# A change to a kernel

A Trainium2 kernel in Tile. Each change is traced through the code before it is run; then its result is given, and at the end why.

## The inputs

From the reference program:

~~~python
D_MODEL = 1024
BATCH = 1
SEQ = 1024
DEPTH = 2
EPS = 1e-6
ROPE_THETA = 10000.0
MASK_VALUE = -1e30
DN_HEADS = 4
DN_DK = 128
DN_DV = 128
DN_CONV = 4
DN_CHUNK = 64
SC_CHANNELS = 512
SC_CONV = 3
HG_HEADS = 4
HG_DK = 128
HG_DV = 128
HG_CHUNK = 64
SWA_PATTERNS = ((128, 1), (512, 4), (2048, 16))
SWA_HEADS = 4
SWA_DH = 128
FFN_HIDDEN = -(-8 * D_MODEL // (3 * 256)) * 256
DN_W = DN_HEADS * DN_DK
DN_VW = DN_HEADS * DN_DV
AB_SPLITS = (2 * DN_W + DN_VW, DN_VW, DN_HEADS, DN_HEADS, SC_CHANNELS, SC_CHANNELS, SC_CHANNELS)
AB_IN = sum(AB_SPLITS)
AB_OUT = DN_VW + SC_CHANNELS
HG_W = HG_HEADS * HG_DK
HG_VW = HG_HEADS * HG_DV
SWA_W = len(SWA_PATTERNS) * SWA_HEADS * SWA_DH
CD_SPLITS = (HG_W, HG_W, HG_VW, HG_VW, SWA_W, SWA_W, SWA_W)
CD_IN = sum(CD_SPLITS)
CD_OUT = HG_VW + SWA_HEADS * SWA_DH
N_EVEN = (DEPTH + 1) // 2
N_ODD = DEPTH // 2
kernel_name = 'hybrid_deltanet_shortconv_hgrn2_dilated_swa'
_drawn_inputs = setup_inputs
def setup_inputs(seed: int = 0) -> dict:
    key = jax.random.key(seed)
    keys = iter(jax.random.split(key, 24))
    f32 = jnp.float32
    def dense(shape, fan_in):
        return jax.random.normal(next(keys), shape, f32) * (fan_in ** -0.5)
    def gain(shape):
        return 1.0 + 0.02 * jax.random.normal(next(keys), shape, f32)
    x = jax.random.normal(next(keys), (BATCH, SEQ, D_MODEL), f32)
    norm_mix_g = gain((DEPTH, D_MODEL))
    norm_ffn_g = gain((DEPTH, D_MODEL))
    norm_final_g = gain((D_MODEL,))
    ab_w_in = dense((N_EVEN, D_MODEL, AB_IN), D_MODEL)
    dn_conv_w = dense((N_EVEN, DN_CONV, 2 * DN_W + DN_VW), DN_CONV)
    dn_a_log = jnp.log(jax.random.uniform(next(keys), (N_EVEN, DN_HEADS), f32, 1.0, 16.0))
    dt = jnp.exp(jax.random.uniform(next(keys), (N_EVEN, DN_HEADS), f32, math.log(1e-3), math.log(1e-1)))
    dn_dt_bias = dt + jnp.log(-jnp.expm1(-dt))
    dn_norm_g = gain((N_EVEN, DN_DV))
    sc_conv_w = dense((N_EVEN, SC_CONV, SC_CHANNELS), SC_CONV)
    ab_w_out = dense((N_EVEN, AB_OUT, D_MODEL), AB_OUT)
    cd_w_in = dense((N_ODD, D_MODEL, CD_IN), D_MODEL)
    hg_lower_bounds = 0.1 * jax.random.normal(next(keys), (N_ODD, HG_W), f32)
    hg_norm_g = gain((N_ODD, HG_DV))
    cd_w_out = dense((N_ODD, CD_OUT, D_MODEL), CD_OUT)
    ffn_w_gate = dense((DEPTH, D_MODEL, FFN_HIDDEN), D_MODEL)
    ffn_w_up = dense((DEPTH, D_MODEL, FFN_HIDDEN), D_MODEL)
    ffn_w_down = dense((DEPTH, FFN_HIDDEN, D_MODEL), FFN_HIDDEN)
    return {'x': x, 'norm_mix_g': norm_mix_g, 'norm_ffn_g': norm_ffn_g, 'norm_final_g': norm_final_g,
            'ab_w_in': ab_w_in, 'dn_conv_w': dn_conv_w, 'dn_a_log': dn_a_log, 'dn_dt_bias': dn_dt_bias,
            'dn_norm_g': dn_norm_g, 'sc_conv_w': sc_conv_w, 'ab_w_out': ab_w_out,
            'cd_w_in': cd_w_in, 'hg_lower_bounds': hg_lower_bounds, 'hg_norm_g': hg_norm_g,
            'cd_w_out': cd_w_out, 'ffn_w_gate': ffn_w_gate, 'ffn_w_up': ffn_w_up, 'ffn_w_down': ffn_w_down}
def setup_inputs(seed=0):
    import zlib
    import numpy as np
    out = dict(_drawn_inputs(seed))
    spreads = {}
    factors = {'norm_ffn_g': 3.262, 'norm_final_g': 2.998, 'dn_norm_g': 7.178, 'hg_norm_g': 8.0}
    for name, (base, spread) in spreads.items():
        noise = np.random.default_rng([zlib.crc32(name.encode()), seed]).standard_normal(out[name].shape)
        drawn = base * np.exp(spread * noise) if base else spread * noise
        out[name] = jnp.asarray(drawn.astype(out[name].dtype))
    for name, factor in factors.items():
        out[name] = (out[name] * factor).astype(out[name].dtype)
    return out
~~~

## The kernel

This version passes the check below. Parts that the changes do not touch are left out, as marked.

~~~python
from contextlib import ExitStack
import numpy as np
import concourse.bass as bass
import concourse.tile as tile
from concourse import mybir
from concourse._compat import with_exitstack
F32 = mybir.dt.float32
F32R = mybir.dt.float32r
I32 = mybir.dt.int32
AF = mybir.ActivationFunctionType
ALU = mybir.AluOpType
PSUM = bass.MemoryType.PSUM
# ... lines 13 to 17 left out
KT = DM // P
NH = 2
HT = 512
# ... lines 21 to 24 left out
KH = KT // 2
# ... lines 26 to 29 left out
R_MIX, R_FFN, R_FIN, R_CONV, R_SC, R_DNG, R_HGG, R_LB, R_ADT, R_END = 0, 16, 32, 40, 88, 100, 101, 102, 106, 114
# ... lines 31 to 41 left out
def hybrid_trunk_kernel(ctx: ExitStack, tc: tile.TileContext, x_t, w_all, w_down, w_ba, vecs, c_f, c_i, c_rope, out):
    nc = tc.nc
    V, S, G, T = nc.vector, nc.scalar, nc.gpsimd, nc.tensor
# ... lines 45 to 53 left out
    ring = ctx.enter_context(pool("ring", side="right"))
# ... lines 55 to 80 left out
        return ring.tile([P, 2, DM], F32R, tag="w", name="w", bufs=4)
# ... lines 82 to 85 left out
            raw = ring.tile([P, DM], F32, tag="raw", name="raw", bufs=2)
# ... lines 87 to 106 left out
    def hk(hn, z, k):
        return hn[k // KH][z][:, k % KH, :]
    def proj(w, hn, order=range(KT), o=None, first=True, last=True, late=False):
# ... lines 110 to 112 left out
    def quarter(pool_=None, name="hn"):
        p, n = (hnp, 8) if pool_ is None else (pool_, 6)
        return tuple(p.tile([P, KH, HT], F32R, tag="hn", name=name + "hl"[z], bufs=n) for z in range(2))
    hd = [[dr.tile([P, KT, HT], F32, name=f"hd{j}{i}") for i in range(NH)] for j in range(3)]
    cat = [[dr.tile([KT, P, HT], F32, name=f"cat{i}{j}") for j in range(NH)] for i in range(2)]
    class Trunk:
# ... lines 119 to 126 left out
        def begin(self, half, src, ds=range(KT)):
            self.h[half] = [self.hp.tile([P, KH, HT], F32, tag=f"h{half}{i}", name=f"h{half}{i}", bufs=1)
# ... lines 129 to 133 left out
        def at(self, half, d):
            return self.h[half][d // KH][:, d % KH, :]
# ... lines 136 to 150 left out
        def sums(self, half, cols=ALL, ahead=0):
# ... lines 152 to 187 left out
        def spread(self, r):
            n = r.shape[1]
            pb = psm()[:, 0:n * P]
            for j in range(n):
                T.transpose(pb[:, j * P:(j + 1) * P], r[:, j:j + 1].to_broadcast([P, P]), ident)
            return pb
        def save(self, half, d, dst):
            dma(dst[:, d, :], self.at(half, d))
        def scale(self, half, row, pb, ks=range(KT)):
            for k in ks:
                h = self.at(half, k)
                V.scalar_tensor_tensor(h, h, vec[:, row + k:row + k + 1], pb, op0=MULT, op1=MULT)
        def norm(self, half, row, dg=None):
            pb = self.spread(self.rms(half) if dg is None else dg)
            hn = [quarter(), quarter()]
            for k in range(KT):
                self.scale(half, row, pb, (k,))
# ... lines 205 to 209 left out
    def norm_first(tr, row, dg):
        pb = tr.spread(dg)
        b11, b21 = quarter(), quarter()
        for i, q in enumerate((b11, b21)):
            for k in (0, 2):
                tr.scale(0, row, pb, range(i * KH + k, i * KH + k + 2))
                splits(q, tr.h[0][i], ((k, k + 2),))
        return b11, b21
    class Up:
        def __init__(self, layer, left):
# ... lines 220 to 225 left out
            self.x, self.y, self.z, self.u2, self.g1, self.c22 = {}, {}, {}, {}, {}, {}
# ... lines 227 to 230 left out
        def raw(self, kind, f, spare=False):
            t = self.left.tile([P, DM], F32, tag="spare", name="raw", bufs=1) if spare else \
                ring.tile([P, DM], F32, tag="raw", name="raw", bufs=2)
            dma(t, self.source(kind, f))
            return t
# ... lines 236 to 248 left out
        def named(self, f, u, left, right):
            v = u.rearrange("p z (k c) -> p z k c", k=KT)
            for i, n in enumerate((left, right)):
                if n:
                    self.units[f][n] = tuple(v[:, z, i * KH:(i + 1) * KH] for z in range(2))
# ... lines 254 to 269 left out
        def prod(self, o, f, name, b, first=True, last=True, ks=range(KH), late=False):
# ... lines 271 to 298 left out
        def p6(self, f, t2):
            self.prod(self.x[f], f, "s2", t2, first=False)
            s = self.u2[f] = self.kept(f < 3, "u2")
# ... lines 302 to 317 left out
        def end12(self, f, b22):
# ... lines 319 to 322 left out
            V.tensor_tensor(h, self.u2.pop(f), z, op=ADD)
# ... lines 324 to 370 left out
        def run(self, tr, row, b11, b21, hx, close, left, right):
            E = mybir.EngineType
            with tc.manual_schedule(engines={E.PE, E.DVE, E.Activation, E.Pool}):
                b22, t3, t4 = self.turn(tr, row, b11, b21, hx, close, left, right)
# ... lines 375 to 426 left out
        def last_pair(self, b11, b21, b22, t1, t2, t3, t4, hx):
# ... lines 428 to 430 left out
                return self.left.tile([P, DM], F32, tag="spare", name="raw", bufs=1)
# ... lines 432 to 434 left out
                return ring.tile([P, DM], F32, tag="raw", name="raw", bufs=2)
# ... lines 436 to 439 left out
            def operand(p=None):
                raw, n = raws.pop(0)
                q = (p or hnp).tile([P, KH, HT], F32R, tag="hn", name="hidq", bufs=6 if p else 8)
# ... lines 443 to 496 left out
        def turn(self, tr, row, b11, b21, hx, close, left, right):
            def sub(eng, dst, x, y):
                eng.tensor_tensor(dst, x, y, op=SUB)
            xa = hx.tile([P, 2, DM], F32, tag="hn", name="xa", bufs=6)
            xu = hx.tile([P, 2, DM], F32R, tag="hn", name="xu", bufs=6)
            for i, kind in enumerate("gu"):
                dma(xa[:, i, :], self.source(kind, 1))
            ga, sa = xa[:, 0, :], xa[:, 1, :]
            w2 = self.raw("g", 2, True)
            u0, g0 = (ring.tile([P, DM], F32, tag="raw", name="raw", bufs=2) for _ in range(2))
            dma(g0, self.source("g", 0))
            dma(u0, self.source("u", 0))
            V.tensor_tensor(sa[:, HT:], sa[:, :HT], sa[:, HT:], op=ADD)
            sub(V, sa[:, :HT], sa[:, HT:], ga[:, :HT])
            split(xu[:, 0, :], xu[:, 1, :], sa)
            self.named(1, xu, "s2", "s1")
            self.part_a(0, g0)
            self.part_a(1, ga)
            self.part_a(2, w2)
            s = self.sums(g0, u0)
            sub(G, u0[:, :HT], g0[:, :HT], u0[:, :HT])
            sub(G, g0[:, HT:], g0[:, HT:], s[:, :HT])
            low = self.prepared(0, s, "s2", "s1")
            self.p1(0, b11)
            low()
# ... lines 522 to 526 left out
            pb = tr.spread(dg)
# ... lines 528 to 533 left out
            (a0, b0), (a1, b1) = tr.h[0], tr.h[1]
# ... lines 535 to 538 left out
            def comb(t, dst, x, y, between=lambda: None):
                for c in (lo, hi):
                    sub(V, dst[:, c, :], x[:, c, :], y[:, c, :])
# ... lines 542 to 547 left out
            def rest(t, src):
                for c in (lo, hi):
                    sub(V, t[1][:, c, :], src[:, c, :], t[0][:, c, :].bitcast(F32))
            tr.scale(1, row, pb, (0,))
            g = [self.snap(0)]
            low = self.prepared(0, u0, "s3", "a22")
            s = self.left.tile([P, DM], F32, tag="s", name="ws", bufs=1)
            sub(G, s[:, HT:], ga[:, HT:], sa[:, :HT])
            tr.scale(1, row, pb, (1, 2, 3))
            comb(t1, a0, a1, a0)
            low()
            u1 = self.raw("u", 1)
            tr.scale(1, row, pb, range(KH, KT))
            low = self.prepared(0, g0, None, "s4")
            low()
            u2 = self.raw("u", 2)
            sub(G, u1[:, :HT], ga[:, :HT], u1[:, :HT])
            rest(t1, a0)
# ... lines 566 to 568 left out
            comb(t2, a0, b1, a0)
            rest(t2, a0)
# ... lines 571 to 573 left out
            V.tensor_tensor(sa[:, HT:], u2[:, :HT], u2[:, HT:], op=ADD)
            sub(V, sa[:, :HT], sa[:, HT:], w2[:, :HT])
            low = self.prepared(2, sa, "s2", "s1")
            sub(G, w2[:, HT:], w2[:, HT:], sa[:, :HT])
            sub(G, u2[:, :HT], w2[:, :HT], u2[:, :HT])
            self.p6(0, t2)
            comb(t3, a1, b1, a1, low)
            self.p6(1, t2)
            rest(t3, a1)
            self.p5(2, t1, psg())
            low = self.prepared(1, u1, "s3", "a22")
            self.p6(2, t2)
            comb(t4, b0, b0, a0, low)
            rest(t4, b0)
            rest(b22, b1)
# ... lines 589 to 602 left out
            low = self.prepared(1, s, None, "s4", us[0])
            low()
            low = self.prepared(2, u2, "s3", "a22", us[1])
            low()
            self.add11(2, g[2])
            self.part(2, w2, None, "s4")
            a, b = self.raw("g", 3), self.raw("u", 3)
            low = self.prepared(3, a, "a11", "a12")
            self.end(0, t4, b22)
            low()
# ... lines 613 to 617 left out
    class Local(Up):
        def __init__(self, left):
# ... lines 620 to 622 left out
            self.b12 = dr.tile([P, KH, HT], F32, name="b12")
            self.units = {f: {} for f in range(len(PAIRS) + 1)}
            self.x, self.y, self.z, self.u2, self.g1, self.c22 = {}, {}, {}, {}, {}, {}
# ... lines 626 to 648 left out
        def silu2(self, f, half, d, x):
            th = self.right.tile([P, HT], F32, tag="sw", name="th", bufs=2)
            S.activation(th, x, AF.Tanh, scale=0.5)
# ... lines 652 to 665 left out
        def decay(self, f, step):
# ... lines 667 to 679 left out
            elif step == 2:
                S.activation(x, x, AF.Exp, scale=-1.0)
            elif step == 3:
                y, c = self.scratch("dy"), self.right.tile([P, HT], F32, tag="c", name="c", bufs=2)
                self.decays[u] += [y, c]
                S.activation(c, x, AF.Ln, scale=self.lb[:, h:h + 1], bias=1.0)
                S.activation(y, x, AF.Ln, scale=1.0, bias=1.0)
            else:
# ... lines 688 to 690 left out
                elif step == 5:
                    S.activation(y, y, AF.Exp, scale=-1.0)
# ... lines 693 to 759 left out
        def add12(self, f):
            h, z = self.u2.pop(f), self.z[f]
# ... lines 762 to 771 left out
        def run(self, tr, row, b11, b21, hx, close, left, right):
# ... lines 773 to 775 left out
            with tc.manual_schedule(engines=engines):
                b22, t3, t4 = self.turn(tr, row, b11, b21, hx, close, left, right)
# ... lines 778 to 798 left out
            n = f + 1
            self.p1(f, b11, True)
            self.copy22(f - 1)
            self.decay(f - 1, 2)
            self.decay(f - 1, 3)
            if not last:
                an = self.raw("g", n, n % 3 == 1)
            else:
                raws = [self.left.tile([P, DM], F32, tag="spare", name="raw", bufs=1),
                        ring.tile([P, DM], F32, tag="raw", name="raw", bufs=2)]
                for raw, j in zip(raws, (8, 9)):
                    dma(raw, w_all[W_AT["cd", j]])
            self.add22(f - 1)
            self.decay(f - 1, 4)
            self.part_b(f, self.s)
            self.sums_late(self.a, self.b, self.s)
            self.p2(f, b21, psm())
            g = self.snap(f)
            self.rope22(f - 1)
            self.decay(f - 1, 5)
            self.decay(f, 0)
            self.end21(f - 1, t4)
            self.add11(f)
            self.part_c(f, self.b)
            self.rope11(f)
            self.decay(f, 1)
            self.end12(f - 1, b22)
            self.p6(f, t2)
            self.rope21(f - 1)
            self.part_d(f, self.a)
            self.decay(f - 1, 6)
            if not last:
                bn = self.raw("u", n, n % 3 == 2)
            self.add12(f - 1)
            if not last:
                self.part_a(n, an)
            self.decay(f - 1, 7)
            self.store()
            self.p5(f, t1, psg())
            if last:
                self.lead_w = [unit(), unit()]
                split(self.lead_w[0][:, 0, :], self.lead_w[0][:, 1, :], raws[0])
                self.lead_raw = raws[1]
            self.rope12(f - 1)
            if not last:
                self.s = self.sums(an, bn)
                self.a, self.b = an, bn
            else:
                self.back = [ring.tile([P, DM], F32, tag="raw", name="raw", bufs=2) for _ in range(2)]
                for i, raw in enumerate(self.back):
                    dma(raw.rearrange("p (k t) -> p k t", k=2), self.b12[:, 2 * i:2 * i + 2, :])
            if f == 3:
                self.bounds()
            self.store()
            self.p7(f, t3)
        def early(self, hx):
            def sub(eng, dst, x, y):
                eng.tensor_tensor(dst, x, y, op=SUB)
            xa = hx.tile([P, 2, DM], F32, tag="hn", name="xa", bufs=6)
            xu = hx.tile([P, 2, DM], F32R, tag="hn", name="xu", bufs=6)
            u0, g0 = (ring.tile([P, DM], F32, tag="raw", name="raw", bufs=2) for _ in range(2))
            dma(g0, self.source("g", 0))
            for i, kind in enumerate("gu"):
                dma(xa[:, i, :], self.source(kind, 1))
            dma(u0, self.source("u", 0))
            w2 = self.raw("g", 2, True)
            ga, sa = xa[:, 0, :], xa[:, 1, :]
            self.part_a(0, g0)
            low1 = self.prepared(1, ga, "a11", "a12")
            V.tensor_tensor(sa[:, HT:], sa[:, :HT], sa[:, HT:], op=ADD)
            sub(V, sa[:, :HT], sa[:, HT:], ga[:, :HT])
            split(xu[:, 0, :], xu[:, 1, :], sa)
            self.named(1, xu, "s2", "s1")
            low2 = self.prepared(2, w2, "a11", "a12")
            s = self.sums(g0, u0)
            sub(G, u0[:, :HT], g0[:, :HT], u0[:, :HT])
            sub(G, g0[:, HT:], g0[:, HT:], s[:, :HT])
            low = self.prepared(0, s, "s2", "s1")
            self.begun = ga, sa, w2, u0, g0, (low1, low, low2)
        def turn(self, tr, row, b11, b21, hx, close, left, right):
# ... lines 879 to 894 stand in the diff
            self.p2(2, b21, psm())
            tr.short.close()
            self.snaps = left("snaps")
            (a0, b0), (a1, b1) = tr.h[0], tr.h[1]
            lo, hi = slice(0, 2), slice(2, 4)
            t1, b22 = quarter(name="t1"), quarter(name="b22")
            t2, t3, t4 = quarter(hx, "t2"), quarter(hx, "t3"), quarter(hx, "t4")
            self.t12 = t1, t2
            def comb(t, dst, x, y, between=lambda: None):
                for c in (lo, hi):
                    sub(V, dst[:, c, :], x[:, c, :], y[:, c, :])
                    high(t, dst, (c,))
                    if c is lo:
                        between()
            def high(t, src, cs=(lo, hi)):
                for c in cs:
                    S.copy(t[0][:, c, :], src[:, c, :])
            def rest(t, src):
                for c in (lo, hi):
                    sub(V, t[1][:, c, :], src[:, c, :], t[0][:, c, :].bitcast(F32))
            g = [self.snap(0)]
# ... lines 916 to 937 stand in the diff
            high(b22, b1)
# ... lines 939 to 954 stand in the diff
            self.right = right("local")
            us = self.take()
            self.right.tile([P, 8], F32, name="pad")
            self.lb, self.omlb = (self.right.tile([P, 4], F32, name=n) for n in ("lb", "omlb"))
            self.lbe = self.right.tile([P, 8], F32, name="lbe")
            self.rmask = self.right.tile([P, HT], F32, name="rmask")
            self.table = self.right.tile([P, 2, T_LEN], F32, name="rope")
            dma(self.table, c_rope)
            dma(self.rmask, c_f[:, C_RM:C_END])
            self.p7(0, t3)
            self.copy22(0)
            self.add22(0)
# ... lines 967 to 972 stand in the diff
            self.add11(2)
            a = self.raw("g", 3)
            self.end21(0, t4)
            self.rope21(0)
            self.part(2, u2, "s3", "a22")
            b = self.raw("u", 3)
            self.end12(0, b22)
            self.add12(0)
            self.part(2, w2, None, "s4")
            self.end21(1, t4)
            self.rope21(1)
            self.part(3, a, "a11", "a12")
            self.end12(1, b22)
            self.add12(1)
            self.s = self.sums(a, b)
            while self.stores or self.adds:
                self.flush()
            self.p7(2, t3)
            self.a, self.b = a, b
            return b22, t3, t4
    def down(layer, up, tr, hx, hr, src, step, after):
        NK = NF // 2
        places = iter("hhxxxx" "hhhhxx" "hhxxxx" "hhhhxx" "hhxxxx" "xxhhhh")
        x = [up.bank, psm(), psm(), psm()]
        z = [psg(), psg(), psu(), psu()]
        def weights(src, n):
            w = unit()
            raw = ring.tile([P, DM], F32, tag="raw", name="raw", bufs=2)
            dma(raw[:, 0:n], src)
            split(w[:, 0, 0:n], w[:, 1, 0:n], raw[:, 0:n])
            return w
        def operand(src, i):
            n = min(2, NK - 2 * i)
            p, b = (hx, 6) if next(places) == "x" else (hnp, 8)
            q = p.tile([P, KH, HT], F32R, tag="hn", name="hidq", bufs=b)
            raw = hr.tile([P, 2, HT], F32, tag="hr", name="hr", bufs=2)
            dma(raw[:, 0:n], src[2 * i:2 * i + n].rearrange("f p t -> p f t"))
            split(q[:, 0:n, :], q[:, 2:2 + n, :], raw[:, 0:n])
            return q
        def add(half, d, o, cols=ALL, done=True):
            h = tr.at(half, d)[:, cols]
            with tc.high_priority(offset=100):
                V.tensor_tensor(h, h, o[:, cols], op=ADD)
            if done:
                after(half, d, cols)
        def last(part, d):
            a, b = slice(0, HT // 2), slice(HT // 2, HT)
            with tc.manual_schedule(engines={mybir.EngineType.PE, mybir.EngineType.DVE}):
                oa, ob = psu(), psm()
                part(oa, range(NK), a)
                add(1, d, oa, a)
                part(ob, range(3), b)
                parts = tr.sums(1, a)
                part(ob, range(3, 5), b)
                r = tr.inverse(*parts)
                part(ob, range(5, 8), b)
                pb = tr.spread(r)
                part(ob, range(8, NK), b)
                scaled(1, a, pb, ((0, 2),))
                add(1, d, ob, b)
                scaled(1, a, pb, ((2, 4), (4, 6)))
                r = tr.rms_direct(1, b)
                scaled(1, a, pb, ((6, 8),))
                scaled(1, b, tr.spread(r))
        def s1_done(q):
            if layer == 1 and q == 3:
                add(1, q, z[q], done=False)
        def s3_done(q):
            add(1, q + 4, x[q], done=False)
            add(1, q + 4, z[q])
        wd, sd = w_down[layer], up.sums_d
        b1, b2 = slice(0, NK), slice(NK, NF)
        products = (
            (wd[0, 0], up.hid[0, b1], x, True, lambda q: add(0, q, x[q], done=False)),
            (wd[0, 1], up.hid[0, b2], z, True, lambda q: add(0, q, z[q])),
            (sd[3], up.ts[0], z, True, s1_done),
            (sd[0], up.ts[1], x, False, lambda q: add(1, q, x[q], done=False)),
            (sd[2], up.ts[2], x, False, s3_done),
            (wd[1, 1], up.ts[3], x, False, lambda q: add(0, q + 4, x[q])),
            (sd[1], up.hid[1, b2], z, False, lambda q: add(1, q, z[q])))
        ops = {0: up.lead}
        for n, (w_src, _, banks, new, then) in enumerate(products):
# ... lines 1055 to 1062 left out
            for q in range(4):
# ... lines 1064 to 1083 left out
                if n < 4 and q % 2 == 0:
                    tr.load(n // 2, src[n // 2], range(n % 2 * KH + q, n % 2 * KH + q + 2))
# ... lines 1086 to 1091 left out
    def out_proj(name, cat_d, tr, src, order, half, hp, ahead=None):
        qs = {}
        for i, k in enumerate(order):
            if k // KH not in qs:
                qs[k // KH] = quarter()
# ... lines 1097 to 1111 left out
        if ahead:
            w = wload((name, 0), (name, 1))
            early = proj(wk(w, 0), qs, order[:KH], psu(), last=False)
# ... lines 1115 to 1117 left out
        for d0, n in ((0, 4), (4, 2), (6, 2)) if layer and not half else ((0, 2), (2, 2), (4, 2), (6, 2)):
# ... lines 1119 to 1127 left out
            for i, o in enumerate(os_):
                if early is not None:
                    o, early = proj(wk(now, 0), qs, order[KH:], early, first=False), None
# ... lines 1131 to 1136 left out
    def mixer_ab(hn, rb, hp, tr, first, later, second, close, wba, steps):
# ... lines 1138 to 1160 left out
        sums = psm()
# ... lines 1162 to 1183 left out
        ka, kb = range(KH), range(KH, KT)
# ... lines 1185 to 1200 left out
        os3.append(proj(wk(wvz, 0), hn[0], (0, 1), last=False))
        u, raw = later
# ... lines 1203 to 1205 left out
        proj(wk(wvz, 0), hn[0], (2,), os3[2], first=False, last=False)
        r = tr.inverse(*parts)
        proj(wk(wvz, 0), hn[0], (3, 4, 5), os3[2], first=False, last=False)
        pb = tr.spread(r)
        proj(wk(wvz, 0), hn[0], (6, 7), os3[2], first=False)
        second(0, (0, 1))
        S.copy(rb[0], pb)
# ... lines 1213 to 1224 left out
        proj(wk(wqk, 1), hn[1], range(1, KT), early[1, 1], first=False)
# ... lines 1226 to 1228 left out
        with ExitStack() as es:
# ... lines 1230 to 1237 left out
            def scalars():
                with ExitStack() as e2:
# ... lines 1240 to 1245 left out
                    S.activation(t1, t1, AF.Exp, scale=-1.0)
# ... lines 1247 to 1335 left out
            if True:
# ... lines 1337 to 1339 left out
                def conv_silu(h, which, w, half, carry, d):
# ... lines 1341 to 1346 left out
                    row = R_CONV + which * 4 + h
                    for j in range(4):
                        src = xp[:, j:j + HT]
                        wj = vec[:, row + 12 * j:row + 12 * j + 1]
# ... lines 1351 to 1355 left out
                    S.activation(th, a, AF.Tanh, scale=0.5)
# ... lines 1357 to 1492 left out
            def delta(yd, xd, load_al, load_cx):
# ... lines 1494 to 1566 left out
                def values(c):
# ... lines 1568 to 1571 left out
                    u2 = None
                    if c < 7:
                        u2 = bt("u2", bufs=1)
                        V.tensor_tensor(u2, v4(pu), hb(sca["cu"][:, c, :]), op=MULT)
                    u = bt("u", bufs=1)
                    S.copy(u, v4(pu))
                    uu[c] = u, u2
                def state(c):
                    cx, sp_, u2 = cxs[c], sts[c], uu[c][1]
                    p2 = psm()
                    for h in range(4):
                        T.matmul(p2[:, h * P:(h + 1) * P], cx[:, h, 0:P], u2[:, h, :], start=True, stop=True)
# ... lines 1584 to 1673 left out
    def mixer_cd(hn, hp, qkd, wv):
# ... lines 1675 to 1679 left out
        with ExitStack() as es:
# ... lines 1681 to 1686 left out
            def v_rows(w, tick, dst, tts=range(8)):
                v = [u.rearrange("p z (k e) -> p z k e", k=KH) for u in w]
                for tt in tts:
# ... lines 1690 to 1692 left out
                    mm3(o[:, 0:256], [(hk(hn[half], 0, k)[:, t], hk(hn[half], 1, k)[:, t], v[k // KH][:, 0, k % KH],
                                       v[k // KH][:, 1, k % KH]) for k in range(KT)])
# ... lines 1695 to 1712 left out
            def halves_of(w, half, tick):
                o = proj(w, hn[half], range(KH), last=False)
                tick(0.5)
                return proj(w, hn[half], range(KH, KT), o, first=False)
# ... lines 1717 to 1849 left out
            def hgrn_gates(tick):
                ws = [wload(("cd", 12 + 2 * i), ("cd", 13 + 2 * i)) for i in range(2)]
                for h in range(4):
                    for half in range(NH):
# ... lines 1854 to 1858 left out
                        S.activation(xg, halves_of(wk(ws[h // 2], h % 2), half, tick), AF.Tanh, scale=0.5)
# ... lines 1860 to 1909 left out
            class Attend:
# ... lines 1911 to 1921 left out
                def scores(self, n):
# ... lines 1923 to 1934 left out
                    for j, jj, m, z in self.blocks(n):
                        mk = swam if m == 2 else swam[:, P:]
                        nm = self.st[:, j, 0:1]
                        with tc.high_priority(offset=200):
                            V.tensor_tensor_reduce(s[:, z], o[:, z], mk, -SCALE, 3e38, ADD, MIN, nm)
                            S.activation(s[:, z], s[:, z], AF.Exp, scale=-1.0, bias=nm, accum_out=self.st[:, j, 1:2])
                def short_scores(self):
# ... lines 1942 to 1950 left out
                    for j in range(8):
                        z = slice(j * 64, (j + 1) * 64)
                        nm = self.st[:, j, 0:1]
                        with tc.high_priority(offset=200):
                            V.tensor_tensor_reduce(s[:, z], o[:, z], swam2, -SCALE, 3e38, ADD, MIN, nm)
                            S.activation(s[:, z], s[:, z], AF.Exp, scale=-1.0, bias=nm, accum_out=self.st[:, j, 1:2])
# ... lines 1957 to 2019 left out
            def combine(h, g, ol, sums):
# ... lines 2021 to 2033 left out
                S.activation(w3, w3, AF.Exp, scale=-1.0)
# ... lines 2035 to 2041 left out
                for p in range(1, 3):
                    for j in range(4):
                        x, w = t[p][:, j, 0:P], w3[:, p, j:j + 1]
                        S.activation(x, x, AF.Copy, scale=w)
# ... lines 2046 to 2128 left out
    tr = Trunk(es)
# ... lines 2130 to 2132 left out
    w0, w1 = ((unit(), ring.tile([P, DM], F32, tag="raw", name="raw", bufs=2)) for _ in range(2))
# ... lines 2134 to 2141 left out
    hn = [[quarter(), quarter()] for _ in range(NH)]
    rb = [hp.tile([P, HT], F32, name=f"rb{half}") for half in range(NH)]
    def scaled_in(half, d):
        x, g = tr.at(half, d), vec[:, R_MIX + d:R_MIX + d + 1]
        hi, lo = hk(hn[half], 0, d), hk(hn[half], 1, d)
        S.activation(hi, x, AF.Copy, scale=g)
        V.scalar_tensor_tensor(lo, x, g, hi.bitcast(F32), op0=MULT, op1=SUB)
    def second(step, ds=None, r=[]):
        if step < 2:
            for d in ds or range(KH * step, KH * step + KH):
# ... lines 2152 to 2161 left out
        u, raw = unit(), ring.tile([P, DM], F32, tag="raw", name="raw", bufs=2)
# ... lines 2163 to 2186 left out
        u, raw = w
# ... lines 2188 to 2197 left out
    ring.tile([P, 24], F32, name="pad")
# ... lines 2199 to 2209 left out
    def finish(half, dg):
        pb = tr.spread(dg)
        for k in range(KT):
            tr.scale(half, R_FIN, pb, (k,))
            if k % 2:
                dma(out[half, k - 1:k + 1].rearrange("k p t -> p k t"), tr.h[half][k // KH][:, k % KH - 1:k % KH + 1, :])
    def gain(half, d, cols=ALL):
        h = tr.at(half, d)[:, cols]
        S.activation(h, h, AF.Copy, scale=vec[:, R_FIN + d:R_FIN + d + 1])
    def scaled(half, cols, pb, ks=((0, 2), (2, 4), (4, 6), (6, 8))):
        for a, b in ks:
            h = tr.h[half][a // KH][:, a % KH:a % KH + b - a, cols]
            V.tensor_tensor(h, h, pb[:, None, :].to_broadcast([P, b - a, pb.shape[1]]), op=MULT)
            dma(out[half, a:b, :, cols].rearrange("k p t -> p k t"), h)
    for layer in range(2):
# ... lines 2225 to 2239 left out
        tr = Trunk(es)
        row = R_FFN + layer * KT
        if layer == 0:
            ahead[0] = tr
        for half in range(NH):
            steps = begun if half + layer == 0 else out_proj(("abo", "cdo")[layer], cat[layer][half], tr, residual[half],
                             ((4, 5, 6, 7, 0, 1, 2, 3), (0, 1, 2, 4, 5, 6, 3, 7))[layer], half, hp)
            for d, _ in enumerate(steps):
# ... lines 2248 to 2251 left out
                if half == 1 and d == 3:
                    b1 = norm_first(tr, row, dg)
        mes.close()
        hes = ExitStack()
        with ExitStack() as fes:
            hx = hes.enter_context(pool("hx"))
            up = Up(layer, fes.enter_context(pool("sums")))
            up.run(tr, row, *b1, hx, es.close, lambda n: fes.enter_context(pool(n)),
# ... lines 2260 to 2262 left out
        with ExitStack() as fes:
# ... lines 2264 to 2267 left out
            def after(half, d, cols):
                with tc.high_priority(offset=100):
                    tr.piece(half, d, cols=cols, n=(d + half * KH) % KT, alone=half == 1)
# ... lines 2271 to 2283 left out
        hn, residual = nxt, hd[1]
# ... lines 2285 to 2347 left out
~~~

## The check

Each version is built for the chip and then run in the instruction-level simulator with its race detector on. The run must end, and the outputs must be finite and agree with the reference within bounds. A version can fail by a data race, a semaphore race, a deadlock, NaN or inf, wrong values, a read of memory that it has not written, or a refusal by the build. The simulator fills memory that was never written with NaN and refuses most reads of bytes that still belong to an earlier tile. Tile gives a tile its slot at its first write; tiles of one tag take their slots in the order in which the code first writes them, while other ready work may be reordered; a deadlock over slots is found when the kernel is built.

## Change 1, to the kernel above

~~~diff
--- before.py
+++ after.py
@@ -879,16 +879,17 @@
             def sub(eng, dst, x, y):
                 eng.tensor_tensor(dst, x, y, op=SUB)
             ga, sa, w2, u0, g0, lows = self.begun
+            lows[0]()
+            lows[2]()
             self.p1(0, b11)
             parts = tr.sums(1)
             y = self.y[0] = psg()
             self.prod(y, 0, "a12", b21, last=False, ks=(0,))
             dg = tr.inverse(*parts)
-            lows[0]()
+            lows[1]()
             self.prod(y, 0, "a12", b21, first=False, ks=(1, 2, 3))
             pb = tr.spread(dg)
-            tr.scale(1, row, pb, (0,))
-            lows[2]()
+            tr.scale(1, row, pb, range(KH))
             self.p1(1, b11)
             self.p2(1, b21, psg())
             self.p1(2, b11)
@@ -916,22 +917,19 @@
             low = self.prepared(0, u0, "s3", "a22")
             s = self.left.tile([P, DM], F32, tag="s", name="ws", bufs=1)
             sub(G, s[:, HT:], ga[:, HT:], sa[:, :HT])
-            tr.scale(1, row, pb, (1, 2, 3))
             dma(self.b12, a1)
             comb(t1, a0, a1, a0)
-            lows[1]()
-            rest(t1, a0)
             low()
             u1 = self.raw("u", 1)
+            rest(t1, a0)
             tr.scale(1, row, pb, range(KH, KT))
             low = self.prepared(0, g0, None, "s4")
-            low()
-            u2 = self.raw("u", 2)
-            sub(G, u1[:, :HT], ga[:, :HT], u1[:, :HT])
             self.p5(0, t1, psm())
             self.p5(1, t1, psm())
             g.append(self.snap(1))
             comb(t2, a0, b1, a0)
+            low()
+            u2 = self.raw("u", 2)
             rest(t2, a0)
             self.add11(0)
             g.append(self.snap(2))
@@ -939,16 +937,16 @@
             V.tensor_tensor(sa[:, HT:], u2[:, :HT], u2[:, HT:], op=ADD)
             sub(V, sa[:, :HT], sa[:, HT:], w2[:, :HT])
             low = self.prepared(2, sa, "s2", "s1")
-            sub(G, w2[:, HT:], w2[:, HT:], sa[:, :HT])
-            sub(G, u2[:, :HT], w2[:, :HT], u2[:, :HT])
             self.p6(0, t2)
             comb(t3, a1, b1, a1, low)
             self.p6(1, t2)
+            sub(V, u1[:, :HT], ga[:, :HT], u1[:, :HT])
             rest(t3, a1)
             self.p5(2, t1, psg())
             low = self.prepared(1, u1, "s3", "a22")
             self.p6(2, t2)
             comb(t4, b0, b0, a0, low)
+            sub(V, w2[:, HT:], w2[:, HT:], sa[:, :HT])
             rest(t4, b0)
             rest(b22, b1)
             close()
@@ -967,6 +965,7 @@
             self.p7(1, t3)
             self.copy22(1)
             self.add22(1)
+            sub(V, u2[:, :HT], w2[:, :HT], u2[:, :HT])
             self.add11(1)
             low = self.prepared(1, s, None, "s4", us)
             low()
~~~

### Trace

1. The hunks in order:
 - Hunk 1: `lows[0]()` and `lows[2]()` move ahead of `self.p1(0, b11)`. `lows[1]()` takes the old place of `lows[0]()`. The scale of k=0 becomes `range(KH)`.
 - Hunk 2: the scale of 1..3 and the late `lows[1]()` go. `rest(t1, a0)` follows the u1 load. The low of g0 and the u2 load move behind `comb(t2, ...)`. The Pool subtraction into u1 goes.
 - Hunk 3: the two Pool subtractions into w2 and u2 go. The u1 subtraction, on Vector, stands before `rest(t3, a1)`. The w2 subtraction, on Vector, stands between `comb(t4, ...)` and `rest(t4, b0)`.
 - Hunk 4: the u2 subtraction, on Vector, stands before `add11(1)`.

2. Which low is which? `self.begun` ends in `(low1, low, low2)`: index 0 is ga (f=1), 1 is s (f=0), 2 is w2 (f=2). The readers are `p1(1)`, `p5(0)`/`p6(0)` and `p1(2)`. Each of the three is called once, before its first printed reader.

3. Is b12 saved correctly? `(a0, b0), (a1, b1) = tr.h[0], tr.h[1]`, so a1 is half 1, k 0..3. `tr.scale(1, row, pb, range(KH))` precedes both `dma(self.b12, a1)` and `comb(t1, a0, a1, a0)`. Each k is scaled once, and 4..7 still come before the readers of b1. pb keeps its last reader at `range(KH, KT)`, before the two `p5(..., psm())`, so its bank is held no later in the order.

4. Ring tag "raw", 2 slots, order u0, g0, u1, u2, a, b. u1 takes u0's slot after `low()` of u0. u2 takes g0's: its last reader is the moved low of g0, which precedes `self.raw("u", 2)`. a takes u1's, last read by the low inside `comb(t4, ...)`. b takes u2's, after `self.part(2, u2, "s3", "a22")`. No load precedes its old slot's last reader.

5. Tag "w", 4 slots, assuming one unit per preparation (the body is left out). Units 1 to 4 are g0, ga, w2, s. Units 5 to 8 are u0, g0's s4, sa, u1, whose predecessors' readers are p1/p2 of f=0, 1, 2, then `p5(0)`/`p6(0)`. Each stands before the new first write, and the changes do not alter the order of these first writes.

6. Tag "s": the new "ws" is first written by Pool. If `sums` uses that tag, the old reader `lows[1]()` now stands earlier, which removes a late read.

7. Values of the moved subtractions. u1: ga[:, :HT] has no writer in turn, and the result precedes `prepared(1, u1, ...)`. w2: sa[:, :HT] is last written before `prepared(2, sa, ...)`; the result precedes `part(2, w2, None, "s4")`. u2: w2[:, :HT] is never altered, the sum over u2 was taken earlier, and the result precedes `part(2, u2, ...)`. The order of the pair does not matter, since they touch different bytes. All operands are F32 SBUF from partition 0, legal on Vector; tile dependencies order the cross-engine accesses.

8. Tag "hn" in hx, 6 slots of 8 KiB: xa, xu, then t2, t3, t4 with two each make 8 tiles. The seventh, t4[0], takes xa's slot. Its first write is the ScalarE copy in `comb(t4, ...)`, while the new w2 subtraction reads sa, part of xa, afterwards in the code. Is this a deadlock?

9. Vector order: b0 lo, `low()` of u1, b0 hi, the w2 subtraction, then `rest(t4, b0)`. ScalarE holds at the copy of lo until xa is released. The b0 subtractions need no t4[0]. The low of u1 needs its high half, issued earlier by `prepared(1, u1, ...)`; the engine work inside low is left out, though its use as a between-step points to Vector. The w2 subtraction needs only w2 and sa. So Vector reaches it, xa is released and ScalarE goes on. `rest(t4, b0)`, the first Vector instruction that needs t4[0], comes afterwards. The Trainium skill says these queues are strict FIFO; what makes this placement matter is that `turn` is traced inside `tc.manual_schedule(engines=engines)`, which keeps Vector's instructions in the written order. The cycle does not form.

10. The eighth, t4[1], takes xu's slot: readers `p5(1, t1)` and `p6(1, t2)` precede `rest(t4, b0)`. The ga reader in the u1 subtraction precedes the t4 copy.

11. Do the early lows block Vector? They wait on the ga and w2 loads and on high halves from `early`; nothing those need is traced after `p1(0)`. `tr.spread(dg)` on TensorE needs dg, computed before `lows[1]()`. `rest(t1, a0)` precedes `p5(0, t1)`.

12. No fault is found. The riskiest access is the read of sa behind t4[0]'s first write, closed by its place ahead of `rest(t4, b0)`. What remains open is the hidden body of low. The forecast is a pass.

Verdict before the run: it passes the check (chance of passing: 86 in 100).

### Result

The version passed the check.

## Why change 1 passed

A near version deadlocked:

~~~text
DeadlockException: Deadlock detected!
Tile raw_9750 (needed by I-9751, InstDMACopy from kernel.py::234) is waiting for a slot of tag 'spare' of pool 'sums' (bufs=1); all of that tag's slots are held by raw_9298.
Tile t4l_9439 (needed by I-9578, InstTensorTensor from kernel.py::880) is waiting for a slot of tag 'hn' of pool 'hx' (bufs=6); all of that tag's slots are held by t2h_9434, t2l_9435, t3h_9436, t3l_9437, t4h_9438, xa_9290.
Tile raw_9659 (needed by I-9660, InstDMACopy from kernel.py::234) is waiting for a slot of tag 'raw' (without tag= or offset=, a tile's tag is its name) of pool 'ring' (bufs=2); all of that tag's slots are held by raw_9462, raw_9637.
[cut]
~~~

From that version to this one:

~~~diff
--- before.py
+++ after.py
@@ -925,5 +925,4 @@
             tr.scale(1, row, pb, range(KH, KT))
             low = self.prepared(0, g0, None, "s4")
-            u2 = self.raw("u", 2)
             self.p5(0, t1, psm())
             self.p5(1, t1, psm())
@@ -931,4 +930,5 @@
             comb(t2, a0, b1, a0)
             low()
+            u2 = self.raw("u", 2)
             rest(t2, a0)
             self.add11(0)
@@ -947,4 +947,5 @@
             self.p6(2, t2)
             comb(t4, b0, b0, a0, low)
+            sub(V, w2[:, HT:], w2[:, HT:], sa[:, :HT])
             rest(t4, b0)
             rest(b22, b1)
@@ -965,5 +966,4 @@
             self.copy22(1)
             self.add22(1)
-            sub(V, w2[:, HT:], w2[:, HT:], sa[:, :HT])
             sub(V, u2[:, :HT], w2[:, :HT], u2[:, :HT])
             self.add11(1)
~~~

The tight place is tag "hn" of pool `hx`: six slots for `xa`, `xu` and the halves of `t2`, `t3`, `t4`. The last of those, the low half of `t4`, is first written by `rest(t4, b0)` on Vector and needs the slot of `xa`. The last printed reader of `xa` is `sub(V, w2[:, HT:], w2[:, HT:], sa[:, :HT])`, since `sa` is `xa[:, 1, :]`. This version places it directly before `rest(t4, b0)`, so Vector releases `xa` and then meets the write that needs it.

The near version had that subtraction after `add22(1)`, behind `rest(t4, b0)` on the same engine. Its message says `t4l_9439`, needed by the InstTensorTensor I-9578, waits while t2h, t2l, t3h, t3l, t4h and `xa_9290` hold all six slots. Vector stood at the write, and the reader that would free `xa` stood behind it. The rule is from the code and the message: in an in-order engine stream, a slot's last reader must precede the write waiting for the slot. The waits on 'spare' and 'raw' are likely downstream: the readers of `w2` and `u2` come later. Moving the `u2` load is likely unrelated to the cycle. No run isolates it.

On a chip. No chip run of this version is shown, and a pass in the simulator leaves that open.

The trace in hindsight. The forecast was right, and step 9 decided it: the w2 subtraction precedes `rest(t4, b0)`.
Step 8, "t4[0], takes xa's slot", is false. The near message has t4h and `xa_9290` both holding slots, so t4h had the slot of `xu` and t4l waits for that of `xa`. Step 10, "t4[1], takes xu's slot", is false in the same way. Step 9, "ScalarE holds at the copy of lo until xa is released", falls with them: that copy needs only the slot of `xu`. Step 12, "the read of sa behind t4[0]'s first write", names the wrong tile in the same way: the write that the read of `sa` must precede is that of t4[1], in `rest(t4, b0)`.
Step 4, "order u0, g0", is false by first write: `early` has `dma(g0, ...)` before `dma(u0, ...)`.
Steps 5, 6 and 9 leaned on left-out bodies of the preparations, `sums` and `low`. The pass settles that they do not block here.

To carry over. When a subtraction moves from Pool to an in-order Vector stream, list the tiles it reads last and check that it precedes, on Vector, the first write of any tile that needs one of their slots.
